# A change to a kernel

A Trainium2 kernel in raw Bass for eight cores. Each change is traced through the code before it is run; then its result is given, and at the end why.

## The inputs

From the reference program:

~~~python
D_MODEL = 1024
BATCH = 4
SEQ = 8192
DEPTH = 1
ATT_HEADS = 8
ATT_KV_HEADS = 2
ATT_HEAD_DIM = 64
WINDOW = 128
ATT_BLOCK = 128
RET_HEADS = 4
RET_QK_DIM = 64
RET_V_DIM = 128
RET_CHUNK = 128
ROT_BASE = 10000.0
ATT_WIDTH = ATT_HEADS * ATT_HEAD_DIM
ATT_KV_WIDTH = ATT_KV_HEADS * ATT_HEAD_DIM
RET_QK_WIDTH = RET_HEADS * RET_QK_DIM
RET_WIDTH = RET_HEADS * RET_V_DIM
MIX_WIDTH = ATT_WIDTH + RET_WIDTH
IN_SPLITS = (ATT_WIDTH, ATT_KV_WIDTH, ATT_KV_WIDTH, ATT_WIDTH,
             RET_QK_WIDTH, RET_QK_WIDTH, RET_WIDTH, RET_WIDTH)
IN_WIDTH = sum(IN_SPLITS)
RMS_EPS = 1e-6
GN_EPS = 1e-6
NEG_INF = -1e30
kernel_name = "hymba_swa_sink_retention_hybrid"
def setup_inputs(seed: int = 0) -> dict:
    key = jax.random.key(seed)
    ks = jax.random.split(key, 8)
    x = jax.random.normal(ks[0], (BATCH, SEQ, D_MODEL), jnp.float32)
    norm_g = 1.0 + 0.02 * jax.random.normal(ks[1], (DEPTH, D_MODEL), jnp.float32)
    w_in = jax.random.normal(ks[2], (DEPTH, D_MODEL, IN_WIDTH), jnp.float32) * D_MODEL ** -0.5
    att_sinks = 0.5 * jax.random.normal(ks[3], (DEPTH, ATT_HEADS), jnp.float32)
    ret_gn_g = 1.0 + 0.02 * jax.random.normal(ks[4], (DEPTH, RET_WIDTH), jnp.float32)
    w_out = jax.random.normal(ks[5], (DEPTH, MIX_WIDTH, D_MODEL), jnp.float32) * MIX_WIDTH ** -0.5
    final_g = 1.0 + 0.02 * jax.random.normal(ks[6], (D_MODEL,), jnp.float32)
    return {"x": x, "norm_g": norm_g, "w_in": w_in, "att_sinks": att_sinks,
            "ret_gn_g": ret_gn_g, "w_out": w_out, "final_g": final_g}
~~~

## The kernel

This version passes the check below. Parts that the changes do not touch are left out, as marked.

~~~python
import math
from contextlib import ExitStack
import numpy as np
import ml_dtypes
import concourse.bass as bass
import concourse.mybir as mybir
from concourse.bass_utils import run_bass_kernel_spmd
F32 = mybir.dt.float32
BF16 = mybir.dt.bfloat16
AF = mybir.ActivationFunctionType
ALU = mybir.AluOpType
AX = mybir.AxisListType
D = 1024
NCORES = 8
SEQ = 8192
HALF = SEQ // 2
CH = 128
RMS_EPS = 1e-6
GN_EPS = 1e-6
NEG = -30000.0
ATT_SCALE = 64 ** -0.5
SCHEDULE = True
SP_LEAD, TR_LEAD = 250, 120
NPE = 2
DEFAULT_OPTS = dict(
# ... lines 26 to 40 left out
G_BANKS = (3, 4, 5, 6)
A_RV, A_AK, A_AV, A_RQ, A_RK = 0, 512, 640, 768, 1024
B_AQ, B_AZ, B_RZ = 0, 512, 1024
WA = 1280
WB = 1536
WP = 1280
class Buf:
    __slots__ = ("name", "last_w", "readers", "excl", "owner")
    def __init__(self, name, excl=False):
        self.owner = None
        self.name = name
        self.last_w = None
        self.readers = []
        self.excl = excl
class Op:
    __slots__ = ("eng", "fn", "deps", "signals", "val", "queue", "inc", "wait_all", "idx", "cost", "t0", "t1",
                 "urg", "alts", "is_dma", "tag")
    def __init__(self, alts, queue, inc, wait_all, is_dma):
        self.alts = alts
        self.eng = next(iter(alts)) if len(alts) == 1 else None
# ... lines 61 to 73 left out
class Sched:
    ENGS = ("pe", "act", "dve", "pool", "sp")
    CROSS_CHUNK = ("kTa", "Vaug", "Sbfp", "S", "Mk", "const", "misc", "W", "wstage", "c", "junk", "tb", "gate", "qk")
    def __init__(self):
        self.cur_chunk = None
        self.streams = {e: [] for e in self.ENGS}
        self.queues = {}
        self.n_ops = 0
        self.cur_tag = 'init'
    def add(self, eng, fn=None, reads=(), writes=(), dmaq=None, wait_all=False, cost=None):
        if isinstance(eng, str):
            alts = {eng: fn}
        elif isinstance(eng, dict):
            alts = dict(eng)
        else:
            alts = {e: fn for e in eng}
        if dmaq is None:
            op = Op(alts, None, 1, False, False)
        else:
            op = Op(alts, dmaq, 16, wait_all, True)
        deps = []
        seen = set()
        is_pe = op.eng == "pe"
        def dep(o):
            if o is None or o is op or id(o) in seen:
                return
            if is_pe and o.eng == "pe" and not o.is_dma and dmaq is None:
                return
            seen.add(id(o))
            deps.append(o)
        for b in reads:
            dep(b.last_w)
            if b.excl:
                for r in b.readers:
                    if r.eng is None or op.eng is None or r.eng != op.eng:
                        dep(r)
        for b in writes:
            dep(b.last_w)
            for r in b.readers:
                dep(r)
        for b in reads:
            b.readers.append(op)
            if (b.owner is not None and self.cur_chunk is not None and b.owner != self.cur_chunk
                    and not b.name.startswith(self.CROSS_CHUNK)):
                raise AssertionError(f"slot {b.name} holds chunk {b.owner} but stage {self.cur_tag} of chunk "
                                     f"{self.cur_chunk} reads it")
        for b in writes:
            b.last_w = op
            b.readers = []
            b.owner = self.cur_chunk
        for o in deps:
            o.signals = True
        op.deps = deps
        if dmaq is not None:
            op.signals = True
        op.idx = self.n_ops
        op.tag = self.cur_tag
        if cost is not None:
            op.cost = dict(cost)
        self.n_ops += 1
        for e in alts:
            self.streams[e].append(op)
        return op
    def estimate_costs(self):
        class Rec:
            def __init__(self):
                self.name = None
                self.args = None
                self.kw = None
            def __getattr__(self, name):
                def f(*a, **kw):
                    self.name, self.args, self.kw = name, a, kw
                    return None
                return f
        def free_size(ap):
            n = 1
            for d in ap.shape[1:]:
                n *= d
            return n
# ... lines 153 to 194 left out
    def schedule(self, window=40, lat=0.2, dma_lat=4.5, urgency=True, bin_us=0.5, bias=None, bias_pre=None):
# ... lines 196 to 205 left out
        INF = 1 << 60
# ... lines 207 to 223 left out
        def ready_time(op):
            t = 0.0
            for d in op.deps:
                if d.t1 is None:
                    return None
                t = max(t, d.t1 + lat)
            return t
        BIN = self.bin_us
        while remaining:
            best = None
            cand = {}
            for e in self.ENGS:
# ... lines 236 to 246 left out
                while i < n and cnt < w:
# ... lines 248 to 258 left out
                    i += 1
            for fin, st, e, op in cand.values():
                key = (int(st / BIN), op.urg, st, op.idx)
                if best is None or key < best[0]:
                    best = (key, e, op, st)
            assert best is not None, "scheduler deadlock"
            _, e, op, st = best
            op.t0 = st
            op.eng = e
            op.fn = op.alts[e]
            if e == "sp":
                free_at[e] = st + op.cost[e]
                dma_free = max(st + 1.0, dma_free) + op.cost["dma"]
                op.t1 = dma_free + 1.0
            else:
                op.t1 = st + op.cost[e]
                free_at[e] = op.t1
            remaining -= 1
# ... lines 277 to 279 left out
    def finalize(self):
        self.totals = {}
        self.queues = {}
        for e in self.ENGS:
            for op in self.streams[e]:
                if op.eng is None:
                    op.eng = e
                    op.fn = op.alts[e]
                if op.eng != e:
                    continue
# ... lines 290 to 303 left out
    def emit(self, nc, block, sems, final_waits):
        engmap = {"pe": block.tensor, "act": block.scalar, "dve": block.vector,
                  "pool": block.gpsimd, "sp": block.sync}
        for eng in self.ENGS:
            stream = self.streams[eng]
            def body(e, stream=stream, eng=eng):
                waited = {}
                for op in stream:
# ... lines 312 to 316 left out
                    if op.signals:
                        ins.then_inc(sems[op.queue], op.inc)
                if eng == "sp":
                    for q in final_waits:
                        if self.totals.get(q, 0) > 0:
                            e.wait_ge(sems[q], self.totals[q])
            engmap[eng](body)
def build_program(NP, NM, opts=None):
    NT = NP + NM
    opts = dict(DEFAULT_OPTS, **(opts or {}))
    nc = bass.Bass("TRN2", target_bir_lowering=False)
    S = Sched()
    es = ExitStack()
    def dram(name, shape, dt, kind="ExternalInput"):
        return nc.dram_tensor(name, list(shape), dt, kind=kind).ap()
    x_d = dram("x_all", [NT * CH, D], F32)
    cs_d = dram("cs_pre", [128, NP * 64], F32)
    dk_d = dram("dk_pre", [128, NP * 4], F32)
    tab_d = dram("tabs", [NM * CH, 512], F32)
    wk_d = dram("w_k", [128, 8 * 256], F32)
    wr_d = dram("w_r", [8 * 128, 2 * WP], F32)
    wo_d = dram("w_o", [D, D], F32)
    g_d = dram("g_col", [128, 8], F32)
    fg_d = dram("fg_rep", [128, D], F32)
    gn_d = dram("gn_col", [128, 4], F32)
    snk_d = dram("sinks_rep", [128, 8], F32)
    msk_d = dram("masks", [128, 512], BF16)
    cz_d = dram("causal01", [128, 512], F32)
    cd_d = dram("cdtab", [128, 256], F32)
    idb_d = dram("ident_bf", [128, 128], BF16)
    out_d = dram("out", [NM * CH, D], F32, kind="ExternalOutput")
    def sb(name, shape, dt):
        return es.enter_context(nc.sbuf_tensor(name, list(shape), dt))
    Wa = sb("Wa", [128, 8, WA], BF16)
    Wb = sb("Wb", [128, 8, WB], BF16)
    Wo = sb("Wo", [128, 8, D], BF16)
    g_col = sb("g_col_s", [128, 8], F32)
    vmean = sb("vmean", [128, 4], F32)
    fg_rep = sb("fg_rep_s", [128, D], F32)
    gn_col = sb("gn_col_s", [128, 8], F32)
    sinks = sb("sinks_s", [128, 8], F32)
    negsinkmax = sb("negsinkmax", [128, 1], F32)
    masks = sb("masks_s", [128, 512], BF16)
    causal = sb("causal_s", [128, 512], F32)
    cdtab = sb("cdtab_s", [128, 256], F32)
    ident_bf = sb("ident_bf_s", [128, 128], BF16)
    chalf = sb("chalf", [128, 8], F32)
    neghalf = sb("neghalf", [128, 8], F32)
    cst = sb("cst", [128, 8], F32)
    sinkmax = sb("sinkmax", [128, 1], F32)
    ones_bf = sb("ones_bf", [128, 128], BF16)
    sinks2 = sb("sinks2", [128, 8], F32)
    b_const = Buf("const")
    b_Wa_k, b_Wa_rest, b_Wb, b_Wo = ([Buf(f"{n}{k}") for k in range(8)] for n in ("Wak", "War", "Wb", "Wo"))
    b_Wa = b_Wa_k + b_Wa_rest
    NST = 3
    wstage = [sb(f"wstage{i}", [128, WP], F32) for i in range(NST)]
    b_wstage = [Buf(f"wstage{i}") for i in range(NST)]
    def slots(name, n, shape, dt):
        return [sb(f"{name}{i}", shape, dt) for i in range(n)], [Buf(f"{name}{i}") for i in range(n)]
    NX = 7
    xs, b_xs = slots("xs", NX, [128, D], F32)
    NTB = 5
    tb_all = sb("tb", [128, NTB * 512], F32)
    tb = [tb_all[:, i * 512:(i + 1) * 512] for i in range(NTB)]
    b_tb = [Buf(f"tb{i}") for i in range(NTB)]
    junk = sb("junk", [128, D], BF16)
    b_junk = Buf("junk")
    stat, b_stat = slots("stat", 4, [128, 4], F32)
    hh, b_hh = slots("hh", 2, [128, D], BF16)
    hT, b_hT = slots("hT", 2, [128, D], BF16)
    aqT, b_aqT = slots("aqT", 2, [128, 512], BF16)
    NKV = 4
    kTa = [[sb(f"kTa{i}_{g}", [128, 128], BF16) for g in range(2)] for i in range(NKV)]
    b_kTa = [Buf(f"kTa{i}") for i in range(NKV)]
    Vaug, b_Vaug = slots("Vaug", NKV, [128, 2, 65], BF16)
    rotu, b_rotu = slots("rotu", 1, [128, 512], F32)
    rotw, b_rotw = slots("rotw", 1, [128, 512], F32)
    qkp_all = sb("qkp", [128, 2 * 1024 + 128], BF16)
    qkp = [qkp_all[:, i * 1024:(i + 1) * 1024] for i in range(2)]
    b_qk = [Buf(f"qk{i}") for i in range(2)]
    qkT, b_qkT = slots("qkT", 2, [128, 8, 128], BF16)
    rv, b_rv = slots("rv", 3, [128, 512], BF16)
    gate_all = sb("gate", [128, 2048], F32)
    gate = [gate_all[:, i * 1024:(i + 1) * 1024] for i in range(2)]
    b_gate = [Buf(f"gate{i}") for i in range(2)]
    dkt = sb("dkt", [128, NP * 4], F32)
    b_dkt = Buf("c_dkt")
    PT = [[sb(f"PT{i}_{u}", [128, 1024], BF16) for u in range(2)] for i in range(2)]
    b_PT = [[Buf(f"PT{i}_{u}") for u in range(2)] for i in range(2)]
    qk_pre = [PT[1][i // 2][:, (i % 2) * 512:(i % 2 + 1) * 512] for i in range(4)]
    b_qk_pre = [Buf(f"qkpre{i}") for i in range(4)]
    sqq, b_sqq = slots("sqq", 1, [128, 512], BF16)
    sqk, b_sqk = slots("sqk", 1, [128, 128], BF16)
    Mq, b_Mq = slots("Mq", 2, [128, 2], F32)
    Mk, b_Mk = slots("Mk", 3, [128, 2], F32)
    tmpc, b_tmpc = slots("tmpc", 2, [128, 8], F32)
    negC, b_negC = slots("negC", 2, [128, 2], F32)
    osq, b_osq = slots("osq", 1, [128, 512], F32)
    esk, b_esk = slots("esk", 2, [128, 8], F32)
    scD, b_scD = slots("scD", 2, [128, 512], BF16)
    Sst = sb("Sst", [128, 2, 128], F32)
    b_S = Buf("S")
    Sbf, b_Sbf = slots("Sbfp", 2, [128, 2, 128], BF16)
    den, b_den = slots("den", 2, [128, 16], F32)
    gns, b_gns = slots("gns", 2, [128, 12], F32)
    gg, b_gg = slots("gg", 1, [128, 512], F32)
    mix, b_mix = slots("mix", 2, [128, D], BF16)
    mixT, b_mixT = slots("mixT", 2, [128, D], BF16)
    yy, b_yy = slots("yy", 2, [128, D], F32)
    pre_slots = list(zip(hh + PT[0] + [mixT[0]] + mix + [mixT[1]], b_hh + b_PT[0] + [b_mixT[0]] + b_mix + [b_mixT[1]]))
    NHS = len(pre_slots)
    pre_slots = [pre_slots[(i - NP) % NHS] for i in range(NHS)]
    hh, b_hh = [a for a, _ in pre_slots], [b for _, b in pre_slots]
    def hx(c):
        return c % NHS if c < NP else (NP + (c - NP) % 2) % NHS
    Gbf, GT = yy[0][:].bitcast(BF16), yy[1][:].bitcast(BF16)
    b_Gbf, b_GT = b_yy
    stat2, b_stat2 = slots("stat2", 2, [128, 4], F32)
    ps_all = es.enter_context(nc.psum_tensor("ps", [128, 8 * 512], F32))
    banks = [ps_all[:, i * 512:(i + 1) * 512] for i in range(8)]
    b_bank = [Buf(f"bank{i}", excl=True) for i in range(8)]
    pools = {k: list(v) for k, v in opts["pools"].items()}
    rr = {"A": 0, "B": 0}
    def alloc(pool):
        lst = pools[pool]
        i = lst[rr[pool] % len(lst)]
        rr[pool] += 1
        return banks[i], b_bank[i]
    def alloc_pair(pool):
        lst = pools[pool]
        rr[pool] += rr[pool] % 2
        i = lst[rr[pool] % len(lst)]
        rr[pool] += 2
        return ps_all[:, i * 512:(i + 2) * 512], [b_bank[i], b_bank[i + 1]]
    qnames = ["pe", "act", "dve", "pool", "const", "constB", "cs0", "cs1", "dkt", "th0", "th1", "tm0", "tm1", "tq0", "tq1"]
    qnames += [f"ws{i}" for i in range(NST)]
    qnames += [f"xl{i}" for i in range(NX)] + [f"tl{i}" for i in range(5)] + [f"st{i}" for i in range(2)]
    sems = {q: es.enter_context(nc.semaphore(q)) for q in qnames}
    block = es.enter_context(nc.Block())
    def dma(eng_ap_out, eng_ap_in):
        return lambda e: e.dma_start(out=eng_ap_out, in_=eng_ap_in)
    def _flt(engines):
        if not opts["use_pool"]:
            e2 = tuple(x for x in engines if x != "pool")
            return e2 if e2 else engines
        return engines
    def cp(out, in_, engines=("act", "dve")):
        engines = _flt(engines)
        d = {}
        for en in engines:
            if en == "act":
                d[en] = lambda e: e.activation(out=out, in_=in_, func=AF.Copy)
            else:
                d[en] = lambda e: e.tensor_copy(out=out, in_=in_)
        return d
    def tt(out, in0, in1, op, engines=("dve", "pool")):
        engines = _flt(engines)
        return {en: (lambda e: e.tensor_tensor(out=out, in0=in0, in1=in1, op=op)) for en in engines}
    def scale_rows(out, in_, col, n, engines=("act", "dve", "pool")):
        engines = _flt(engines)
        d = {}
        for en in engines:
            if en == "act":
                d[en] = lambda e: e.activation(out=out, in_=in_, func=AF.Copy, scale=col)
            elif en == "dve":
                d[en] = lambda e: e.tensor_scalar(out=out, in0=in_, scalar1=col, scalar2=None, op0=ALU.mult)
            else:
                d[en] = lambda e: e.tensor_tensor(out=out, in0=in_, in1=col.to_broadcast([128, n]), op=ALU.mult)
        return d
    consts = [(ident_bf, idb_d), (g_col, g_d)]
    consts_late = [(gn_col[:, 0:4], gn_d), (sinks, snk_d), (cdtab, cd_d), (masks, msk_d), (causal, cz_d), (fg_rep, fg_d)]
    for t, d_ in consts:
        last_const = S.add("sp", dma(t[:, :], d_[:, :]), writes=[Buf("c")], dmaq="const", wait_all=True)
    b_const.last_w = last_const
    last_const.signals = True
    b_constB = Buf("constB")
    b_misc = Buf("misc")
    b_gnc, b_vmean = Buf("misc_gnc"), Buf("misc_vmean")
    S.add("pool", lambda e: e.memset(neghalf[:], -0.5), writes=[b_misc])
    S.add("pool", lambda e: e.memset(chalf[:], 0.5), writes=[b_misc])
    S.add("pool", lambda e: e.memset(cst[:, 0:1], -ATT_SCALE), writes=[b_misc])
    S.add("pool", lambda e: e.memset(cst[:, 1:2], -1.0), writes=[b_misc])
    S.add("pool", lambda e: e.memset(ones_bf[:], 1.0), writes=[b_misc])
    S.add("pool", lambda e: e.memset(cst[:, 2:3], -0.5 * ATT_SCALE), writes=[b_misc])
    def memset_all(t, val, buf, eng="pool"):
        S.add(eng, lambda e, t=t, val=val: e.memset(t[:], val), writes=[buf])
    for i in range(NKV):
        for g in range(2):
            memset_all(kTa[i][g], 0.0, b_kTa[i])
        memset_all(Vaug[i], 2.0, b_Vaug[i])
    S.add("pool", lambda e: e.memset(qkp_all[:], 0.0), writes=b_qk)
    memset_all(Sst, 0.0, b_S)
    def emit_late_consts():
        for t, d_ in consts_late:
            lc = S.add("sp", dma(t[:, :], d_[:, :]), writes=[Buf("c")], dmaq="constB", wait_all=True)
        b_constB.last_w = lc
        lc.signals = True
        S.add("dve", lambda e: e.tensor_scalar(out=sinks2[:], in0=sinks[:], scalar1=math.log(2.0), scalar2=None, op0=ALU.add),
              reads=[b_constB], writes=[b_misc])
        S.add("dve", lambda e: e.tensor_reduce(out=sinkmax[:], in_=sinks[:], axis=AX.X, op=ALU.max),
              reads=[b_constB], writes=[b_misc])
        S.add("dve", lambda e: e.tensor_scalar(out=negsinkmax[:], in0=sinkmax[:], scalar1=-1.0, scalar2=None,
                                               op0=ALU.mult),
              reads=[b_misc], writes=[b_misc])
        S.add("dve", lambda e: e.tensor_scalar(out=gn_col[:, 4:8], in0=gn_col[:, 0:4], scalar1=0.5, scalar2=None, op0=ALU.mult),
              reads=[b_constB], writes=[b_gnc])
    cast_rr = [0]
    def stage_slot():
        si = cast_rr[0] % NST
        cast_rr[0] += 1
        return wstage[si], b_wstage[si], f"ws{si}"
    def cast(dst, src, col, st_buf, b_dst, gn=False):
        n = dst.shape[-1]
        if col is None:
            alts = {"act": lambda e: e.activation(out=dst, in_=src, func=AF.Copy),
                    "pool": lambda e: e.tensor_copy(out=dst, in_=src)}
        else:
            alts = {"act": lambda e: e.activation(out=dst, in_=src, func=AF.Copy, scale=col),
                    "pool": lambda e: e.tensor_tensor(out=dst, in0=src, in1=col.to_broadcast([128, n]), op=ALU.mult)}
        if not gn:
            alts.pop("pool")
        S.add(alts, reads=[st_buf, b_const] + ([b_gnc] if gn else []), writes=[b_dst])
    def load_wk(half):
        st_t, b_st, q = stage_slot()
        S.add("sp", dma(st_t[:, 0:1024], wk_d[:, half * 1024:(half + 1) * 1024]), writes=[b_st], dmaq=q)
        for i in range(4):
            kb = half * 4 + i
            cast(Wa[:, kb, A_RK:WA], st_t[:, i * 256:(i + 1) * 256], g_col[:, kb:kb + 1], b_st, b_Wa_k[kb])
    def load_wr(kb, part):
        st_t, b_st, q = stage_slot()
        S.add("sp", dma(st_t[:, :], wr_d[kb * 128:(kb + 1) * 128, part * WP:(part + 1) * WP]), writes=[b_st], dmaq=q)
        col = g_col[:, kb:kb + 1]
        if part == 1:
            cast(Wb[:, kb, 256:WB], st_t[:, :], col, b_st, b_Wb[kb])
            return
        v = st_t[:, 0:512].rearrange("p (h e) -> p h e", h=4)
        S.add("dve", lambda e: e.tensor_reduce(out=vmean[:], in_=v, axis=AX.X, op=ALU.add),
              reads=[b_st], writes=[b_vmean])
        S.add("dve", lambda e: e.tensor_scalar(out=vmean[:], in0=vmean[:], scalar1=col,
                                               scalar2=1.0 / 128, op0=ALU.mult, op1=ALU.mult),
              reads=[b_vmean, b_const], writes=[b_vmean])
        S.add("dve", lambda e: e.scalar_tensor_tensor(
            out=Wa[:, kb, 0:512].rearrange("p (h e) -> p h e", h=4), in0=v, scalar=col,
            in1=vmean[:].unsqueeze(2).to_broadcast([128, 4, 128]), op0=ALU.mult, op1=ALU.subtract),
            reads=[b_st, b_vmean, b_const], writes=[b_Wa_rest[kb]])
        cast(Wa[:, kb, 512:1024], st_t[:, 512:1024], col, b_st, b_Wa_rest[kb])
        cast(Wb[:, kb, 0:256], st_t[:, 1024:1280], col, b_st, b_Wb[kb])
    def load_wo(kb):
        st_t, b_st, q = stage_slot()
        S.add("sp", dma(st_t[:, 0:D], wo_d[kb * 128:(kb + 1) * 128, :]), writes=[b_st], dmaq=q)
        cast(Wo[:, kb, :], st_t[:, 0:D], gn_col[:, kb:kb + 1] if kb >= 4 else None, b_st, b_Wo[kb], True)
    w_tasks = {}
    for i in range(16):
        w_tasks.setdefault(min(-4 + (30 * i) // 15, -4 + (i * (NP - 2)) // 15), []).append(
            lambda i=i: load_wr(i // 2, i % 2))
    for i in range(8):
        w_tasks.setdefault(NP - 6 + i, []).append(lambda i=i: load_wo(i))
    def is_main(c):
        return c >= NP
    def st_load(c):
        sx = c % NX
        S.add("sp", dma(xs[sx][:], x_d[c * CH:(c + 1) * CH, :]), writes=[b_xs[sx]], dmaq=f"xl{sx}")
    tb_order = [4, 0, 1, 2, 3]
    NPH = min(NP, 16)
    def load_cs(i):
        lo, hi = (0, NPH) if i == 0 else (16, NP)
        S.add("sp", dma(gate_all[:, lo * 64:hi * 64], cs_d[:, lo * 64:hi * 64]), writes=[b_gate[i]], dmaq=f"cs{i}")
    def st_gen(c):
        if c % 2:
            return
        sl = (c // 2) % 4
        for k in range(2):
            o = tb[sl][:, k * 256:(k + 1) * 256].rearrange("p (c h i) -> p c h i", c=2, h=4)
            cs = gate_all[:, c * 64:(c + 2) * 64].rearrange("p (c k i) -> p k c i", c=2, k=2)[:, k]
            dk = dkt[:, c * 4:(c + 2) * 4].rearrange("p (c h) -> p c h", c=2)
            S.add("pool", lambda e, o=o, cs=cs, dk=dk: e.tensor_tensor(
                out=o, in0=cs.unsqueeze(2).to_broadcast([128, 2, 4, 32]),
                in1=dk.unsqueeze(3).to_broadcast([128, 2, 4, 32]), op=ALU.mult),
                reads=[b_gate[c // 16], b_dkt], writes=[b_tb[sl]], cost={"pool": 0.65})
    def tbx(c):
        return tb_order[(c - NP) % NTB]
    def st_tload(c):
        if is_main(c):
            src, dst = tab_d[(c - NP) * CH:(c - NP + 1) * CH, :], tb[tbx(c)]
        else:
            st_gen(c)
            return
        S.add("sp", dma(dst, src), writes=[b_tb[tbx(c)]], dmaq=f"tl{tbx(c)}")
    def st_front(c):
        sx, st = c % NX, c % 4
        S.add("act", lambda e: e.activation(out=junk[:], in_=xs[sx][:], func=AF.Square,
                                            accum_out=stat[st][:, 0:1]),
              reads=[b_xs[sx]], writes=[b_junk, b_stat[st]])
        S.add("dve", lambda e: e.tensor_scalar(out=stat[st][:, 1:2], in0=stat[st][:, 0:1], scalar1=1.0 / D,
                                               scalar2=RMS_EPS, op0=ALU.mult, op1=ALU.add),
              reads=[b_stat[st]], writes=[b_stat[st]])
        S.add("pool", lambda e: e.tensor_tensor(out=stat[st][:, 2:3], in0=stat[st][:, 1:2],
                                                in1=neghalf[:, 0:1], op=ALU.pow),
              reads=[b_stat[st], b_misc], writes=[b_stat[st]])
        S.add(scale_rows(hh[hx(c)][:], xs[sx][:], stat[st][:, 2:3], D,
                         engines=(opts["hscale_main"] if is_main(c) else opts["hscale_pre"])),
              reads=[b_xs[sx], b_stat[st]], writes=[b_hh[hx(c)]])
    def dma_tr(out, in_, b_out, b_in, q):
        S.add("sp", lambda e: e.dma_start_transpose(out=out.rearrange("p (k t) -> p k t", k=8), in_=in_),
              reads=[b_in], writes=[b_out], dmaq=q, cost={"sp": 1.25, "dma": 4.0})
    def st_T(c):
        if c >= NP + NPE:
            dma_tr(hT[c % 2][:], hh[hx(c)][:], b_hT[c % 2], b_hh[hx(c)], f"th{c % 2}")
            return
        bank, bb = alloc("A")
        pb = bank.bitcast(BF16)
        for kb in range(8):
            S.add("pe", lambda e, kb=kb: e.transpose(pb[:, kb * 128:(kb + 1) * 128],
                                                     hh[hx(c)][:, kb * 128:(kb + 1) * 128], ident_bf[:]),
                  reads=[b_hh[hx(c)], b_const], writes=[bb])
        S.add(cp(hT[c % 2][:], pb[:, 0:1024]), reads=[bb], writes=[b_hT[c % 2]])
    def mm_tok(bank, bb, c0, W, b_W, w0, n, c):
        for kb in range(8):
            S.add("pe", lambda e, kb=kb: e.matmul(bank[:, c0:c0 + n], lhsT=hT[c % 2][:, kb * 128:(kb + 1) * 128],
                                                  rhs=W[:, kb, w0:w0 + n], start=(kb == 0), stop=(kb == 7)),
                  reads=[b_hT[c % 2]] + b_W, writes=[bb])
    def mm_feat(bank, bb, c0, W, b_W, w0, c):
        for kb in range(8):
            S.add("pe", lambda e, kb=kb: e.matmul(bank[:, c0:c0 + 128], lhsT=W[:, kb, w0:w0 + 128],
                                                  rhs=hT[c % 2][:, kb * 128:(kb + 1) * 128],
                                                  start=(kb == 0), stop=(kb == 7)),
                  reads=[b_hT[c % 2]] + b_W, writes=[bb])
    def ev_kv(c, bank, bb):
        sk = c % NKV
        for g in range(2):
            S.add(cp(kTa[sk][g][g * 64:(g + 1) * 64, :], bank[g * 64:(g + 1) * 64, 0:128]),
                  reads=[bb], writes=[b_kTa[sk]])
        S.add(cp(Vaug[sk][:, :, 0:64], bank[:, 128:256].rearrange("p (g d) -> p g d", g=2)),
              reads=[bb], writes=[b_Vaug[sk]])
    def ev_rot(c, bank, bb, nqk):
# ... lines 653 to 674 left out
        S.add("dve", lambda e: e.tensor_tensor(out=u, in0=src, in1=cC.unsqueeze(2).to_broadcast([128, ng, 2, 32]),
                                               op=ALU.mult),
              reads=[bb, b_tb[t3]], writes=[b_rotu[0]])
        S.add("dve", lambda e: e.tensor_tensor(out=w, in0=src, in1=cS.unsqueeze(2).to_broadcast([128, ng, 2, 32]),
                                               op=ALU.mult),
              reads=[bb, b_tb[t3]], writes=[b_rotw[0]])
        S.add(tt(oo[0], spl(u[:, :, 0, :]), spl(w[:, :, 1, :]), ALU.subtract),
# ... lines 682 to 684 left out
    def ev_rv(c, bank, bb, c0=0):
        S.add(cp(rv[c % 3][:], bank[:, c0:c0 + 512]), reads=[bb], writes=[b_rv[c % 3]])
    def norm_q(c, g):
        if g != 0:
            return
        small, bb = alloc("A")
        S.add("pe", lambda e: e.matmul(small[:, 0:512], lhsT=ones_bf[:], rhs=sqq[0][:], start=True, stop=True),
              reads=[b_sqq[0], b_misc], writes=[bb])
        S.add("dve", lambda e: e.tensor_reduce(out=Mq[c % 2][:, 0:1], in_=small[:, 0:512], axis=AX.X, op=ALU.max),
              reads=[bb], writes=[b_Mq[c % 2]])
    def norm_k(c):
        small, bb = alloc("A")
        S.add("pe", lambda e: e.matmul(small[:, 0:128], lhsT=ones_bf[:], rhs=sqk[0][:], start=True, stop=True),
              reads=[b_sqk[0], b_misc], writes=[bb])
        S.add("dve", lambda e: e.tensor_reduce(out=Mk[c % 3][:, 0:1], in_=small[:, 0:128], axis=AX.X, op=ALU.max),
              reads=[bb], writes=[b_Mk[c % 3]])
    def ev_sqk(c, bank, bb):
        S.add("act", lambda e: e.activation(out=sqk[0][:], in_=bank[:, 0:128], func=AF.Square),
              reads=[bb], writes=[b_sqk[0]])
    def shift_chain(c):
        s2 = c % 2
        T_ = tmpc[s2]
# ... lines 707 to 711 left out
        S.add("dve", lambda e: e.tensor_scalar(out=negC[s2][:, 0:1], in0=T_[:, 2:3], scalar1=cst[:, 2:3],
                                               scalar2=negsinkmax[:], op0=ALU.mult, op1=ALU.min),
              reads=[b_tmpc[s2], b_misc], writes=[b_negC[s2]])
        S.add("act", lambda e: e.activation(out=esk[s2][:], in_=sinks2[:], func=AF.Exp, bias=negC[s2][:, 0:1],
                                            scale=1.0),
              reads=[b_misc, b_negC[s2]], writes=[b_esk[s2]])
    pk_bank = [None]
# ... lines 719 to 721 left out
        bank, bb = pk_bank[0]
# ... lines 723 to 733 left out
        s2 = c % 2
# ... lines 735 to 769 left out
    def st_R(c):
        S.add("sp", lambda e: e.dma_start_transpose(out=qkT[c % 2][:], in_=qkp[c % 2]),
              reads=[b_qk[c % 2]], writes=[b_qkT[c % 2]], dmaq=f"tq{c % 2}", cost={"sp": 1.25, "dma": 4.0})
    def st_SC(c):
        s2 = c % 2
        m = c - NP
        sk_cur, sk_prev = c % NKV, (c - 1) % NKV
        for blk in range(2):
# ... lines 778 to 780 left out
            for g in range(2):
                if first:
                    S.add("pe", lambda e, bank=bank, g=g: e.matmul(bank[:, g * 512:(g + 1) * 512], lhsT=ident_bf[:],
                                                                   rhs=masks[:], start=True, stop=False),
                          reads=[b_const, b_constB], writes=[bb[g]])
                S.add("pe", lambda e, bank=bank, sk=sk, g=g, first=first: e.matmul(
                    bank[:, g * 512:(g + 1) * 512], lhsT=kTa[sk][g][:], rhs=aqT[s2][:], start=(not first), stop=True),
                    reads=[b_kTa[sk], b_aqT[s2]], writes=[bb[g]])
            S.add("act", lambda e, blk=blk, bank=bank: e.activation(out=PT[s2][blk][:], in_=bank, func=AF.Exp,
                                                                    bias=negC[s2][:, 0:1], scale=ATT_SCALE),
                  reads=bb + [b_negC[s2]], writes=[b_PT[s2][blk]] + (b_qk_pre if c == NP + 1 else []))
            if first:
# ... lines 793 to 797 left out
    def st_scT(c):
        s2 = c % 2
        bank, bb = alloc("B")
        for j in range(2):
            for r in range(2):
                q = r * 2 + j
                S.add("pe", lambda e, j=j, r=r, q=q: e.matmul(
                    bank[:, q * 128:(q + 1) * 128], lhsT=qkT[s2][:, r * 4 + 2 + j, :], rhs=qkT[s2][:, r * 4 + j, :],
                    start=True, stop=True), reads=[b_qkT[s2]], writes=[bb])
        S.add("dve", lambda e: e.tensor_tensor(out=scD[s2][:], in0=bank, in1=causal[:], op=ALU.mult),
              reads=[bb, b_constB], writes=[b_scD[s2]])
    def st_PV(c):
        s2 = c % 2
        sk_cur, sk_prev = c % NKV, (c - 1) % NKV
        pair, bb = alloc_pair("B")
# ... lines 813 to 828 left out
        ga = gate[s2][:, 0:512].rearrange("p (h d) -> p h d", h=8)
        S.add(tt(ga, ga, den[s2][:, 8:16].unsqueeze(2).to_broadcast([128, 8, 64]), ALU.mult),
              reads=[b_den[s2], b_gate[s2]], writes=[b_gate[s2]])
        S.add("dve", lambda e: e.tensor_tensor(
            out=mix[s2][:, 0:512].rearrange("p (g j d) -> p g j d", g=2, j=4), in0=v[:, :, :, 0:64],
            in1=gate[s2][:, 0:512].rearrange("p (g j d) -> p g j d", g=2, j=4), op=ALU.mult),
            reads=bb + [b_gate[s2]], writes=[b_mix[s2]])
    def st_KV(c):
        sn = (c + 1) % 2
        bank, bb = alloc("B")
# ... lines 839 to 845 left out
        for j in range(2):
            S.add("dve", lambda e, j=j: e.scalar_tensor_tensor(
                out=Sst[:, j, :], in0=Sst[:, j, :], scalar=cdtab[:, j * 128:j * 128 + 1], in1=bank[:, j * 128:(j + 1) * 128],
                op0=ALU.mult, op1=ALU.add), reads=[bb, b_S, b_constB], writes=[b_S])
        S.add(cp(Sbf[sn][:], Sst[:], ("act", "dve", "pool")), reads=[b_S], writes=[b_Sbf[sn]])
    def st_G(c):
        for j in range(2):
            for half in range(2):
                gi = G_BANKS[j * 2 + half]
                S.add("pe", lambda e, j=j, half=half, gi=gi: e.matmul(
                    banks[gi][:, 0:512], lhsT=qk_pre[(c // 2) % 4][:, (c % 2) * 256 + j * 128:(c % 2) * 256 + (j + 1) * 128],
                    rhs=hh[hx(c)][:, half * 512:(half + 1) * 512], start=(c == 0), stop=(c == NP - 1)),
                    reads=[b_hh[hx(c)], b_qk_pre[(c // 2) % 4]], writes=[b_bank[gi]])
        if c < NP - 1:
            return
        for i in range(4):
            S.add(cp(Gbf[:, i * 512:(i + 1) * 512], banks[G_BANKS[i]][:, 0:512]),
                  reads=[b_bank[G_BANKS[i]]], writes=[b_Gbf])
    def st_GT(c):
        for j in range(2):
            bank, bb = alloc("A")
            pb = bank.bitcast(BF16)
            for kb in range(8):
                S.add("pe", lambda e, kb=kb, j=j, pb=pb: e.transpose(
                    pb[:, kb * 128:(kb + 1) * 128], Gbf[:, j * 1024 + kb * 128:j * 1024 + (kb + 1) * 128], ident_bf[:]),
                    reads=[b_Gbf, b_const], writes=[bb])
            S.add(cp(GT[:, j * 1024:(j + 1) * 1024], pb[:, 0:1024]), reads=[bb], writes=[b_GT])
    def st_GF(c):
        bank, bb = alloc("A")
        for j in range(2):
            for kb in range(8):
                S.add("pe", lambda e, kb=kb, j=j: e.matmul(
                    bank[:, j * 256:(j + 1) * 256], lhsT=GT[:, j * 1024 + kb * 128:j * 1024 + (kb + 1) * 128],
                    rhs=Wa[:, kb, A_RV:A_RV + 512].rearrange("p (r j e) -> p j r e", r=2, j=2)[:, j],
                    start=(kb == 0), stop=(kb == 7)),
                    reads=[b_GT] + b_Wa_rest, writes=[bb])
        kv = bank.rearrange("p (j x) -> p j x", j=2)
        for r in range(2):
            S.add("dve", lambda e, r=r: e.tensor_copy(out=Sst[r * 64:(r + 1) * 64, :, :],
                                                      in_=kv[r * 64:(r + 1) * 64, :, r * 128:(r + 1) * 128]),
                  reads=[bb], writes=[b_S])
        S.add(cp(Sbf[NP % 2][:], Sst[:], ("act", "dve", "pool")), reads=[b_S], writes=[b_Sbf[NP % 2]])
    def st_OR(c):
        s2 = c % 2
        bank, bb = alloc("B")
        for j in range(2):
            for r in range(2):
                q = r * 2 + j
                S.add("pe", lambda e, q=q: e.matmul(
                    bank[:, q * 128:(q + 1) * 128], lhsT=scD[s2][:, q * 128:(q + 1) * 128],
                    rhs=rv[c % 3][:, q * 128:(q + 1) * 128],
                    start=True, stop=False), reads=[b_scD[s2], b_rv[c % 3]], writes=[bb])
                S.add("pe", lambda e, j=j, r=r, q=q: e.matmul(
                    bank[:, q * 128:(q + 1) * 128], lhsT=qkT[s2][:, r * 4 + j, :], rhs=Sbf[s2][:, j, :],
                    start=False, stop=True), reads=[b_qkT[s2], b_Sbf[s2]], writes=[bb])
        G = gns[s2]
        S.add("act", lambda e: e.activation(out=osq[0][:], in_=bank, func=AF.Square), reads=[bb], writes=[b_osq[0]])
        S.add("dve", lambda e: e.tensor_reduce(out=G[:, 0:4], in_=osq[0][:].rearrange("p (h e) -> p h e", h=4),
                                               axis=AX.X, op=ALU.add), reads=[b_osq[0]], writes=[b_gns[s2]])
        S.add("dve", lambda e: e.tensor_scalar(out=G[:, 4:8], in0=G[:, 0:4], scalar1=1.0 / 128, scalar2=GN_EPS,
                                               op0=ALU.mult, op1=ALU.add),
              reads=[b_gns[s2]], writes=[b_gns[s2]])
        S.add("pool", lambda e: e.tensor_tensor(out=G[:, 8:12], in0=G[:, 4:8], in1=neghalf[:, 0:4], op=ALU.pow),
              reads=[b_gns[s2], b_misc], writes=[b_gns[s2]])
        S.add("dve", lambda e: e.tensor_tensor(out=gg[0][:], in0=bank, in1=gate[s2][:, 512:1024], op=ALU.mult),
              reads=[bb, b_gate[s2]], writes=[b_gg[0]])
        S.add(tt(mix[s2][:, 512:1024].rearrange("p (h e) -> p h e", h=4), gg[0][:].rearrange("p (h e) -> p h e", h=4),
                 G[:, 8:12].unsqueeze(2).to_broadcast([128, 4, 128]), ALU.mult),
              reads=[b_gg[0], b_gns[s2]], writes=[b_mix[s2]])
    def st_M(c):
        s2 = c % 2
        dma_tr(mixT[s2][:], mix[s2][:], b_mixT[s2], b_mix[s2], f"tm{s2}")
    def st_O(c):
        s2, sx = c % 2, c % NX
        for half in range(2):
            bank, bb = alloc("A")
            for kb in range(8):
                S.add("pe", lambda e, kb=kb, bank=bank, half=half: e.matmul(
                    bank[:, 0:512], lhsT=mixT[s2][:, kb * 128:(kb + 1) * 128],
                    rhs=Wo[:, kb, half * 512:(half + 1) * 512], start=(kb == 0), stop=(kb == 7)),
                    reads=[b_mixT[s2]] + b_Wo, writes=[bb])
            S.add("dve", lambda e, bank=bank, half=half: e.tensor_tensor(
                out=yy[s2][:, half * 512:(half + 1) * 512], in0=bank[:, 0:512],
                in1=xs[sx][:, half * 512:(half + 1) * 512], op=ALU.add),
                reads=[bb, b_xs[sx]], writes=[b_yy[s2]])
        st = stat2[s2]
        S.add("act", lambda e: e.activation(out=junk[:], in_=yy[s2][:], func=AF.Square, accum_out=st[:, 0:1]),
              reads=[b_yy[s2]], writes=[b_junk, b_stat2[s2]])
        S.add("dve", lambda e: e.tensor_scalar(out=st[:, 1:2], in0=st[:, 0:1], scalar1=1.0 / D, scalar2=RMS_EPS,
                                               op0=ALU.mult, op1=ALU.add),
              reads=[b_stat2[s2]], writes=[b_stat2[s2]])
        S.add("pool", lambda e: e.tensor_tensor(out=st[:, 2:3], in0=st[:, 1:2], in1=neghalf[:, 0:1], op=ALU.pow),
              reads=[b_stat2[s2], b_misc], writes=[b_stat2[s2]])
        S.add("dve", lambda e: e.scalar_tensor_tensor(out=yy[s2][:], in0=yy[s2][:], scalar=st[:, 2:3], in1=fg_rep[:],
                                                      op0=ALU.mult, op1=ALU.mult),
              reads=[b_yy[s2], b_stat2[s2], b_constB], writes=[b_yy[s2]])
    def st_store(c):
        s2, m = c % 2, c - NP
        S.add("sp", dma(out_d[m * CH:(m + 1) * CH, :], yy[s2][:]), reads=[b_yy[s2]], dmaq=f"st{s2}")
    def run_stage(name, c):
        if c < 0 or c >= NT:
            return
        main = is_main(c)
        S.cur_tag = name + ('' if main else '_pre')
        S.cur_chunk = c
        if name == "load":
            st_load(c)
        elif name == "front":
            st_front(c)
        elif name == "T":
            st_T(c)
        elif name == "P":
            if main:
                st_P_main(c, 1)
            else:
                st_P_prefix(c)
        elif name == "P2":
            if main:
                st_P_main(c, 2)
        elif name == "tload":
            st_tload(c)
        elif name == "G":
            st_G(c)
        elif name == "GT":
            if c == NP - 1:
                st_GT(c)
        elif name == "GF":
            if c == NP - 1:
                st_GF(c)
        elif not main:
            return
        elif name == "KV":
            st_KV(c)
        elif name == "R":
            st_R(c)
        elif name == "SC":
            st_SC(c)
        elif name == "scT":
            st_scT(c)
        elif name == "PV":
            st_PV(c)
        elif name == "OR":
            st_OR(c)
        elif name == "M":
            st_M(c)
        elif name == "O":
            st_O(c)
        elif name == "store":
            st_store(c)
    order = opts["order"]
    t_first = min(o for n, o, m in order if o is not None)
    for t in range(t_first, NT + 5):
# ... lines 998 to 1000 left out
        if t == t_first + 2:
            load_cs(0)
            S.add("sp", dma(dkt[:, :], dk_d[:, :]), writes=[b_dkt], dmaq="dkt")
        if t == 2 and NP > 16:
            load_cs(1)
# ... lines 1006 to 1020 left out
        S.schedule(window=opts["window"], urgency=opts["urgency"], bin_us=opts["bin_us"], bias=opts["bias"], bias_pre=opts["bias_pre"])
        build_program.last_makespan = S.makespan
    S.finalize()
    S.emit(nc, block, sems, [f"st{i}" for i in range(2)])
    es.close()
    return nc
def _perm_ret_qk():
    idx = []
    for h in range(4):
        base = h * 64
        idx += [base + 2 * i for i in range(32)] + [base + 2 * i + 1 for i in range(32)]
    return np.array(idx)
def _head_order():
    return np.concatenate([np.arange(128) + 128 * (2 * j + r) for r in range(2) for j in range(2)])
def _prefix_tables(pos0_list):
    theta = (1.0 / (10000.0 ** np.linspace(0.0, 1.0, 32, dtype=np.float32))).astype(np.float32)
    gam = 1.0 - 2.0 ** (-5.0 - np.arange(4, dtype=np.float64))
    n_all = len(pos0_list)
    cs = np.zeros((128, n_all, 2, 32), np.float32)
    dk = np.zeros((128, n_all, 4), np.float32)
    for n, p0 in enumerate(pos0_list):
        pos = (p0 + np.arange(128)).astype(np.float32)
        ang = pos[:, None] * theta[None, :]
        cs[:, n, 0], cs[:, n, 1] = np.cos(ang), np.sin(ang)
        dk[:, n] = gam[None, :] ** ((n_all - 1 - n) * 128.0 + 127.0 - np.arange(128.0)[:, None]) / 8.0
    return cs.reshape(128, n_all * 64), dk.reshape(128, n_all * 4)
# ... lines 1047 to 1062 left out
def _static_consts():
# ... lines 1064 to 1067 left out
    t4 = lambda a: np.tile(a, (1, 4))
# ... lines 1069 to 1110 left out
def _shared(norm_g, w_in, att_sinks, ret_gn_g, w_out, final_g):
    sc = _static_consts()
    wk, wr, wo = _prep_weights(w_in, w_out)
    rep = lambda v: np.ascontiguousarray(np.broadcast_to(np.asarray(v, np.float32).reshape(1, -1), (128, np.asarray(v).size)))
    common = dict(w_k=wk, w_r=wr, w_o=wo, g_col=np.ascontiguousarray(np.asarray(norm_g, np.float32).reshape(8, 128).T), fg_rep=rep(final_g), gn_col=np.ascontiguousarray(np.asarray(ret_gn_g, np.float32).reshape(-1)[_head_order()].reshape(4, 128).T),
                  sinks_rep=rep(att_sinks), causal01=sc["causal"], cdtab=sc["cdtab"],
                  ident_bf=sc["ident"].astype(ml_dtypes.bfloat16))
    return dict(sc=sc, common=common)
_PROG = {}
def kernel(x, norm_g, w_in, att_sinks, ret_gn_g, w_out, final_g):
    x = np.asarray(x, np.float32)
    B = x.shape[0]
    NP = NM = HALF // CH
# ... lines 1124 to 1137 left out
~~~

## The check

Each version is built for the chip and then run in the instruction-level simulator with its race detector on. The run must end, and the outputs must be finite and agree with the reference within bounds. A version can fail by a data race, a semaphore race, a deadlock, NaN or inf, wrong values, a read of memory that it has not written, or a refusal by the build. The simulator fills memory that was never written with NaN and refuses most reads of bytes that still belong to an earlier tile.

## Change 1, to the kernel above

~~~diff
--- before.py
+++ after.py
@@ -375,12 +375,13 @@
     def slots(name, n, shape, dt):
         return [sb(f"{name}{i}", shape, dt) for i in range(n)], [Buf(f"{name}{i}") for i in range(n)]
     NX = 7
-    xs, b_xs = slots("xs", NX, [128, D], F32)
+    DE = D + 8
+    xs, b_xs = slots("xs", NX, [128, DE], F32)
     NTB = 5
     tb_all = sb("tb", [128, NTB * 512], F32)
     tb = [tb_all[:, i * 512:(i + 1) * 512] for i in range(NTB)]
     b_tb = [Buf(f"tb{i}") for i in range(NTB)]
-    junk = sb("junk", [128, D], BF16)
+    junk = sb("junk", [128, DE], BF16)
     b_junk = Buf("junk")
     stat, b_stat = slots("stat", 4, [128, 4], F32)
     hh, b_hh = slots("hh", 2, [128, D], BF16)
@@ -412,7 +413,7 @@
     Mk, b_Mk = slots("Mk", 3, [128, 2], F32)
     tmpc, b_tmpc = slots("tmpc", 2, [128, 8], F32)
     negC, b_negC = slots("negC", 2, [128, 2], F32)
-    osq, b_osq = slots("osq", 1, [128, 512], F32)
+    osq, b_osq = slots("osq", 1, [128, 4, 132], F32)
     esk, b_esk = slots("esk", 2, [128, 8], F32)
     scD, b_scD = slots("scD", 2, [128, 512], BF16)
     Sst = sb("Sst", [128, 2, 128], F32)
@@ -423,14 +424,14 @@
     gg, b_gg = slots("gg", 1, [128, 512], F32)
     mix, b_mix = slots("mix", 2, [128, D], BF16)
     mixT, b_mixT = slots("mixT", 2, [128, D], BF16)
-    yy, b_yy = slots("yy", 2, [128, D], F32)
+    yy, b_yy = slots("yy", 2, [128, DE], F32)
     pre_slots = list(zip(hh + PT[0] + [mixT[0]] + mix + [mixT[1]], b_hh + b_PT[0] + [b_mixT[0]] + b_mix + [b_mixT[1]]))
     NHS = len(pre_slots)
     pre_slots = [pre_slots[(i - NP) % NHS] for i in range(NHS)]
     hh, b_hh = [a for a, _ in pre_slots], [b for _, b in pre_slots]
     def hx(c):
         return c % NHS if c < NP else (NP + (c - NP) % 2) % NHS
-    Gbf, GT = yy[0][:].bitcast(BF16), yy[1][:].bitcast(BF16)
+    Gbf, GT = yy[0][:, 0:D].bitcast(BF16), yy[1][:, 0:D].bitcast(BF16)
     b_Gbf, b_GT = b_yy
     stat2, b_stat2 = slots("stat2", 2, [128, 4], F32)
     ps_all = es.enter_context(nc.psum_tensor("ps", [128, 8 * 512], F32))
@@ -492,6 +493,9 @@
     last_const.signals = True
     b_constB = Buf("constB")
     b_misc = Buf("misc")
+    b_fgs, b_gs = Buf("misc_fg"), Buf("const_g")
+    S.add("dve", lambda e: e.tensor_scalar(out=g_col[:, :], in0=g_col[:, :], scalar1=math.sqrt(D), scalar2=None,
+                                           op0=ALU.mult), reads=[b_const], writes=[b_gs])
     b_gnc, b_vmean = Buf("misc_gnc"), Buf("misc_vmean")
     S.add("pool", lambda e: e.memset(neghalf[:], -0.5), writes=[b_misc])
     S.add("pool", lambda e: e.memset(chalf[:], 0.5), writes=[b_misc])
@@ -519,8 +523,10 @@
         S.add("dve", lambda e: e.tensor_scalar(out=negsinkmax[:], in0=sinkmax[:], scalar1=-1.0, scalar2=None,
                                                op0=ALU.mult),
               reads=[b_misc], writes=[b_misc])
-        S.add("dve", lambda e: e.tensor_scalar(out=gn_col[:, 4:8], in0=gn_col[:, 0:4], scalar1=0.5, scalar2=None, op0=ALU.mult),
+        S.add("dve", lambda e: e.tensor_scalar(out=gn_col[:, 4:8], in0=gn_col[:, 0:4], scalar1=0.5 * math.sqrt(128.0), scalar2=None, op0=ALU.mult),
               reads=[b_constB], writes=[b_gnc])
+        S.add("act", lambda e: e.activation(out=fg_rep[:], in_=fg_rep[:], func=AF.Copy, scale=math.sqrt(D)),
+              reads=[b_constB], writes=[b_fgs])
     cast_rr = [0]
     def stage_slot():
         si = cast_rr[0] % NST
@@ -536,7 +542,7 @@
                     "pool": lambda e: e.tensor_tensor(out=dst, in0=src, in1=col.to_broadcast([128, n]), op=ALU.mult)}
         if not gn:
             alts.pop("pool")
-        S.add(alts, reads=[st_buf, b_const] + ([b_gnc] if gn else []), writes=[b_dst])
+        S.add(alts, reads=[st_buf, b_gs] + ([b_gnc] if gn else []), writes=[b_dst])
     def load_wk(half):
         st_t, b_st, q = stage_slot()
         S.add("sp", dma(st_t[:, 0:1024], wk_d[:, half * 1024:(half + 1) * 1024]), writes=[b_st], dmaq=q)
@@ -555,11 +561,11 @@
               reads=[b_st], writes=[b_vmean])
         S.add("dve", lambda e: e.tensor_scalar(out=vmean[:], in0=vmean[:], scalar1=col,
                                                scalar2=1.0 / 128, op0=ALU.mult, op1=ALU.mult),
-              reads=[b_vmean, b_const], writes=[b_vmean])
+              reads=[b_vmean, b_gs], writes=[b_vmean])
         S.add("dve", lambda e: e.scalar_tensor_tensor(
             out=Wa[:, kb, 0:512].rearrange("p (h e) -> p h e", h=4), in0=v, scalar=col,
             in1=vmean[:].unsqueeze(2).to_broadcast([128, 4, 128]), op0=ALU.mult, op1=ALU.subtract),
-            reads=[b_st, b_vmean, b_const], writes=[b_Wa_rest[kb]])
+            reads=[b_st, b_vmean, b_gs], writes=[b_Wa_rest[kb]])
         cast(Wa[:, kb, 512:1024], st_t[:, 512:1024], col, b_st, b_Wa_rest[kb])
         cast(Wb[:, kb, 0:256], st_t[:, 1024:1280], col, b_st, b_Wb[kb])
     def load_wo(kb):
@@ -576,7 +582,7 @@
         return c >= NP
     def st_load(c):
         sx = c % NX
-        S.add("sp", dma(xs[sx][:], x_d[c * CH:(c + 1) * CH, :]), writes=[b_xs[sx]], dmaq=f"xl{sx}")
+        S.add("sp", dma(xs[sx][:, 0:D], x_d[c * CH:(c + 1) * CH, :]), writes=[b_xs[sx]], dmaq=f"xl{sx}")
     tb_order = [4, 0, 1, 2, 3]
     NPH = min(NP, 16)
     def load_cs(i):
@@ -605,16 +611,13 @@
         S.add("sp", dma(dst, src), writes=[b_tb[tbx(c)]], dmaq=f"tl{tbx(c)}")
     def st_front(c):
         sx, st = c % NX, c % 4
-        S.add("act", lambda e: e.activation(out=junk[:], in_=xs[sx][:], func=AF.Square,
+        S.add("act", lambda e: e.activation(out=junk[:, 0:D + 1], in_=xs[sx][:, 0:D + 1], func=AF.Square,
                                             accum_out=stat[st][:, 0:1]),
               reads=[b_xs[sx]], writes=[b_junk, b_stat[st]])
-        S.add("dve", lambda e: e.tensor_scalar(out=stat[st][:, 1:2], in0=stat[st][:, 0:1], scalar1=1.0 / D,
-                                               scalar2=RMS_EPS, op0=ALU.mult, op1=ALU.add),
-              reads=[b_stat[st]], writes=[b_stat[st]])
-        S.add("pool", lambda e: e.tensor_tensor(out=stat[st][:, 2:3], in0=stat[st][:, 1:2],
+        S.add("pool", lambda e: e.tensor_tensor(out=stat[st][:, 2:3], in0=stat[st][:, 0:1],
                                                 in1=neghalf[:, 0:1], op=ALU.pow),
               reads=[b_stat[st], b_misc], writes=[b_stat[st]])
-        S.add(scale_rows(hh[hx(c)][:], xs[sx][:], stat[st][:, 2:3], D,
+        S.add(scale_rows(hh[hx(c)][:], xs[sx][:, 0:D], stat[st][:, 2:3], D,
                          engines=(opts["hscale_main"] if is_main(c) else opts["hscale_pre"])),
               reads=[b_xs[sx], b_stat[st]], writes=[b_hh[hx(c)]])
     def dma_tr(out, in_, b_out, b_in, q):
@@ -899,13 +902,10 @@
                     bank[:, q * 128:(q + 1) * 128], lhsT=qkT[s2][:, r * 4 + j, :], rhs=Sbf[s2][:, j, :],
                     start=False, stop=True), reads=[b_qkT[s2], b_Sbf[s2]], writes=[bb])
         G = gns[s2]
-        S.add("act", lambda e: e.activation(out=osq[0][:], in_=bank, func=AF.Square), reads=[bb], writes=[b_osq[0]])
-        S.add("dve", lambda e: e.tensor_reduce(out=G[:, 0:4], in_=osq[0][:].rearrange("p (h e) -> p h e", h=4),
+        S.add("act", lambda e: e.activation(out=osq[0][:, :, 0:128], in_=bank.rearrange("p (h e) -> p h e", h=4), func=AF.Square), reads=[bb], writes=[b_osq[0]])
+        S.add("dve", lambda e: e.tensor_reduce(out=G[:, 0:4], in_=osq[0][:, :, 0:129],
                                                axis=AX.X, op=ALU.add), reads=[b_osq[0]], writes=[b_gns[s2]])
-        S.add("dve", lambda e: e.tensor_scalar(out=G[:, 4:8], in0=G[:, 0:4], scalar1=1.0 / 128, scalar2=GN_EPS,
-                                               op0=ALU.mult, op1=ALU.add),
-              reads=[b_gns[s2]], writes=[b_gns[s2]])
-        S.add("pool", lambda e: e.tensor_tensor(out=G[:, 8:12], in0=G[:, 4:8], in1=neghalf[:, 0:4], op=ALU.pow),
+        S.add("pool", lambda e: e.tensor_tensor(out=G[:, 8:12], in0=G[:, 0:4], in1=neghalf[:, 0:4], op=ALU.pow),
               reads=[b_gns[s2], b_misc], writes=[b_gns[s2]])
         S.add("dve", lambda e: e.tensor_tensor(out=gg[0][:], in0=bank, in1=gate[s2][:, 512:1024], op=ALU.mult),
               reads=[bb, b_gate[s2]], writes=[b_gg[0]])
@@ -929,19 +929,16 @@
                 in1=xs[sx][:, half * 512:(half + 1) * 512], op=ALU.add),
                 reads=[bb, b_xs[sx]], writes=[b_yy[s2]])
         st = stat2[s2]
-        S.add("act", lambda e: e.activation(out=junk[:], in_=yy[s2][:], func=AF.Square, accum_out=st[:, 0:1]),
+        S.add("act", lambda e: e.activation(out=junk[:, 0:D + 1], in_=yy[s2][:, 0:D + 1], func=AF.Square, accum_out=st[:, 0:1]),
               reads=[b_yy[s2]], writes=[b_junk, b_stat2[s2]])
-        S.add("dve", lambda e: e.tensor_scalar(out=st[:, 1:2], in0=st[:, 0:1], scalar1=1.0 / D, scalar2=RMS_EPS,
-                                               op0=ALU.mult, op1=ALU.add),
-              reads=[b_stat2[s2]], writes=[b_stat2[s2]])
-        S.add("pool", lambda e: e.tensor_tensor(out=st[:, 2:3], in0=st[:, 1:2], in1=neghalf[:, 0:1], op=ALU.pow),
+        S.add("pool", lambda e: e.tensor_tensor(out=st[:, 2:3], in0=st[:, 0:1], in1=neghalf[:, 0:1], op=ALU.pow),
               reads=[b_stat2[s2], b_misc], writes=[b_stat2[s2]])
-        S.add("dve", lambda e: e.scalar_tensor_tensor(out=yy[s2][:], in0=yy[s2][:], scalar=st[:, 2:3], in1=fg_rep[:],
+        S.add("dve", lambda e: e.scalar_tensor_tensor(out=yy[s2][:, 0:D], in0=yy[s2][:, 0:D], scalar=st[:, 2:3], in1=fg_rep[:],
                                                       op0=ALU.mult, op1=ALU.mult),
-              reads=[b_yy[s2], b_stat2[s2], b_constB], writes=[b_yy[s2]])
+              reads=[b_yy[s2], b_stat2[s2], b_fgs], writes=[b_yy[s2]])
     def st_store(c):
         s2, m = c % 2, c - NP
-        S.add("sp", dma(out_d[m * CH:(m + 1) * CH, :], yy[s2][:]), reads=[b_yy[s2]], dmaq=f"st{s2}")
+        S.add("sp", dma(out_d[m * CH:(m + 1) * CH, :], yy[s2][:, 0:D]), reads=[b_yy[s2]], dmaq=f"st{s2}")
     def run_stage(name, c):
         if c < 0 or c >= NT:
             return
~~~

### Trace

1. The hunks, in order:
   - 1a. `DE = D + 8` (1032). `xs` (7 slots) becomes [128, 1032] F32 and `junk` becomes [128, 1032] BF16.
   - 1b. `osq` becomes [128, 4, 132] F32.
   - 1c. `yy` (2 slots) becomes [128, 1032] F32; `Gbf` and `GT` view columns 0:D of it.
   - 1d. New buffers `b_fgs` and `b_gs`; a DVE op scales `g_col` in place by sqrt(1024) = 32.
   - 1e. `gn_col[:, 4:8]` takes 0.5·sqrt(128); an ACT op scales `fg_rep` by 32 in place.
   - 1f. `cast` and two of the DVE ops of `load_wr` read `b_gs` in place of `b_const`.
   - 1g. `st_load` writes `xs[sx][:, 0:D]`.
   - 1h. `st_front` squares 0:D+1, drops the DVE scale-and-epsilon op, and takes the power of `stat[:, 0:1]`.
   - 1i. `st_OR` writes `osq[:, :, 0:128]`, reduces `osq[:, :, 0:129]`, and drops its epsilon op.
   - 1j. `st_O` squares `yy[:, 0:D+1]` and drops its epsilon op; the final multiply and the store use 0:D, and the multiply reads `b_fgs`.

2. Space (1a to 1c). Growth per partition is 7·32 = 224 for `xs`, 16 for `junk`, 64 for `osq` and 64 for `yy`, so 368 bytes. The printed allocations come to about 199,000 bytes with NP = 32, against about 208 KiB (212,992) usable. The fit closes on those numbers.

3. The views of `yy` (1c). Does `yy[0][:, 0:D].bitcast(BF16)` still give 2048 BF16 columns? 1024 F32 columns are 4096 bytes, so 2048 columns. `st_G` writes up to `Gbf[:, 1536:2048]` and `st_GT` up to `GT[:, 1024:2048]`. Both stay inside bytes 0 to 4095 of the row and leave column 1024 untouched.

4. `g_col` scaling (1d, 1f). Can a weight cast read `g_col` before it is scaled, or the DVE op run before the load? The DVE op reads `b_const`, whose `last_w` is the last DMA on queue "const", marked `wait_all=True`; it is the `g_col` load itself. It writes `b_gs`. Every printed user of `col` from `g_col` (`cast`, and the two `load_wr` ops) lists `b_gs`. In-place F32 with an immediate is an ordinary DVE operand form. The `cast` users with `col` None or `gn_col` keep `b_gnc` as well. Other readers of `b_const`, the transposes, use `ident_bf`, which the op does not touch. This closes on the `reads=[st_buf, b_gs]` line.

5. `gn_col` and `fg_rep` (1e). The ACT op on `fg_rep` reads `b_constB`, set after the late loads; `fg_rep` is the last entry of `consts_late`. It writes `b_fgs`, and the only printed reader of `fg_rep`, in `st_O`, now reads `b_fgs`. The name "misc_fg" starts with "misc" and "const_g" with "const", so the `CROSS_CHUNK` assertion does not fire for either. `gn_col[:, 4:8]` keeps its `b_gnc` ordering. Order holds in both.

6. Arithmetic meant by the change. Originally the factor is (sum/1024 + eps)^-0.5, which equals 32·(sum + 1024·eps)^-0.5. The 32 has moved into `g_col` and `fg_rep`, and sqrt(128) into `gn_col`. The remaining term 1024·eps must come from the square of column 1024, so that column needs the value sqrt(1024·1e-6) = 0.032; `osq[:, :, 128]` needs 128·1e-6. Who writes these columns becomes the question of the next steps.

7. Column 1024 of `xs`, first trip. Chunk 0: sx = 0, st = 0. `st_load` runs `dma(xs[sx][:, 0:D], ...)`, writing columns 0 to 1023, bytes 0 to 4095. Then `st_front` on ACT reads `in_=xs[sx][:, 0:D + 1]`, columns 0 to 1024, bytes 0 to 4099. Is there a writer of bytes 4096 to 4099? The printed memsets cover `neghalf`, `chalf`, `cst`, `ones_bf`, `kTa`, `Vaug`, `qkp_all` and `Sst`. The diff adds exactly three entries after `b_misc` (a buffer line and one two-line DVE op), and none names `xs`. The left-out lines are unchanged by the diff, and in the old kernel `xs` had only 1024 columns, so no old line could have addressed column 1024. The hunk offsets (+1, then +4, then +6) match the shown lines, so nothing was added between. The column has no writer.

8. Later trips. Chunk 7 reuses slot 0: again only 0:D is loaded. Chunk 32, the first main chunk, uses slot 4, and chunk 63 uses slot 0, both the same. Each of the seven slots keeps its column 1024 as allocated, so every call of `st_front` meets it, independent of the schedule. Could the bytes belong to an earlier tensor? Each `sb` call enters one `ExitStack` closed at the end, so nothing is written there under another name.

9. Effect of that read. ACTIVATE adds its results along the free dim into the accumulator, as the Trainium skill states on the ScalarE tables page. So `stat[:, 0:1]` takes in the unwritten value. The check fills unwritten memory with NaN, so the power and `hh` would be NaN after it. The unwritten read is the cause and comes first.

10. `osq` column 128. `st_OR` writes `osq[0][:, :, 0:128]` and the DVE reduces `osq[0][:, :, 0:129]`. Offsets 128, 260, 392 and 524 of each partition are read and have no writer; no memset names `osq`. The same fault a second time, later in the run.

11. `yy` column 1024. The two halves in `st_O` write 0:512 and 512:1024, `Gbf` and `GT` stay under 1024, and the final multiply writes 0:D. The Square reads 0:D+1. A third unwritten read, later still.

12. Removed DVE ops: do their ordering edges matter? In `st_front` the pool op reads `b_stat[st]`, whose `last_w` is now the ACT Square, so the dependency is direct. `st_OR` and `st_O` chain the same way through `b_gns` and `b_stat2`. GpSimd operands are SBUF only. No race follows from the removal.

13. Weighing. Orders, space and views hold. The widened reads of `xs`, `osq` and `yy` each take in a column that no line writes; the first is the Square of the first chunk's `st_front`, certain on every schedule. The forecast is a failure by a read of memory never written, with NaN only as its consequence.

Verdict before the run: it reads memory that it has not written, or goes out of bounds (chance of passing: 2 in 100).

### Result

The version read memory that it had not written, or went out of bounds.

~~~text
RuntimeError: Attempt to read data for sbuf tensor xs0 (id: 28) accessed memory that's partially uninitialized
~~~

## Trying a fix

Step 7 found this fault: the message's `xs0` is slot 0, whose column 1024 is squared without a writer. Steps 10 and 11 name the same slip in `osq` and `yy`. A repair must fill these columns with step 6's values once, before each buffer's first use.

~~~diff
--- before.py
+++ after.py
@@ -512,4 +512,7 @@
     S.add("pool", lambda e: e.memset(qkp_all[:], 0.0), writes=b_qk)
     memset_all(Sst, 0.0, b_S)
+    for t, b in zip(xs + yy, b_xs + b_yy):
+        S.add("pool", lambda e, t=t: e.memset(t[:, D:D + 1], math.sqrt(D * RMS_EPS)), writes=[b])
+    S.add("pool", lambda e: e.memset(osq[0][:, :, 128:129], 128 * GN_EPS), writes=[b_osq[0]])
     def emit_late_consts():
         for t, d_ in consts_late:
~~~

Seven `xs` slots and two `yy` slots get 0.032 in column 1024, and `osq` gets 128e-6 in column 128; later writes stop short of these columns. Each memset writes the slot's own buffer, so the first load or copy waits for it and the reader follows through that wait. No space is added. The risk left is a fault in the scaled weights or the dropped ops that the early stop hid; it looks small. Chance of passing: 88 in 100.

The patched version passed the check.

The run confirms that the memsets fill what the reads of `xs`, `osq` and `yy` take in; the patched version was not run on a chip. The patch cures the fault, since the columns now hold the epsilon terms, and no part of the change is given up. Each slot's first write now waits for its memset. The `osq` and `yy` lines were not tested apart from the `xs` line.

## Why change 1 failed

The check refuses a read such as this Square's of memory that was never written, and a widened read of this kind needs a writer for every column it takes in. Before the change, `st_load` filled all 1024 columns of a slot that the Square then read, and epsilon came from `RMS_EPS` and `GN_EPS` as immediates. The change moved epsilon into columns that it left without a writer.

A chip would be harmed too (not run). The Trainium skill's ScalarE tables page says the accumulator output adds the results along the free dim, so leftover bytes would replace epsilon in the sum.

The trace in hindsight. The forecast was right, by the true cause. Step 7 decided it.

One supporting claim in step 7 is false: "so no old line could have addressed column 1024". A whole-tensor slice follows the new shape; the old `xs[sx][:]` would have spanned 1032 columns, column 1024 included. That claim leaned on left-out lines; the message settles that none filled the column of `xs0`. Step 4 names only the transposes as other readers of `b_const`; the mask matmul of `st_SC` lists it too, and it also uses `ident_bf`, so the step's conclusion holds.

The further unwritten reads in steps 10 and 11, on `osq` and `yy`, were not reached in the failing run. The patched version does not have them, since its memsets fill both.

To carry over. When a change folds a constant into an extra column of a reduction, find the line that writes that column in every slot before the first read. Check also that reloads of the slot leave it intact or write its value again.
